# A change to a kernel

A Trainium2 kernel in raw Bass. Each change is traced through the code before it is run; then its result is given, and at the end why.

## The inputs

From the reference program:

~~~python
D_MODEL = 1024
BATCH = 1
SEQ = 1024
DEPTH = 1
DEC_BATCH = 8
DEC_SEQ = 8
PAST_LEN = 2048
PAGE_SIZE = 128
N_HEADS = 8
N_KV_HEADS = 2
REP = N_HEADS // N_KV_HEADS
HEAD_DIM = 64
ATTN_WIDTH = N_HEADS * HEAD_DIM
KV_WIDTH = N_KV_HEADS * HEAD_DIM
WINDOW = 128
ATTN_BLOCK = WINDOW
ROT_DIM = HEAD_DIM // 4
ROPE_THETA = 500000.0
NEG_INF = -1e30
SSM_WIDTH = D_MODEL - ATTN_WIDTH
SSM_GROUP = 16
N_SSM_GROUPS = SSM_WIDTH // SSM_GROUP
SSM_STATE = 64
IN_WIDTH = ATTN_WIDTH + 2 * KV_WIDTH + SSM_WIDTH
PEER_HEADS = 8
N_KEYS = 128
N_EXPERTS = N_KEYS * N_KEYS
PEER_TOPK = 16
PEER_QDIM = 256
PEER_HALF = PEER_QDIM // 2
PEER_CHUNK = 128
RMS_EPS = 1e-5
kernel_name = 'hymba_swa_s5_peer_step'
~~~

The reference program's inputs, by name, type and shape:

~~~text
x_prompt: float32 [1, 1024, 1024]
x_sample: float32 [8, 8, 1024]
cache_k: float32 [1, 8, 128, 2, 64]
cache_v: float32 [1, 8, 128, 2, 64]
state_ssm_re: float32 [1, 8, 32, 64]
state_ssm_im: float32 [1, 8, 32, 64]
norm_mix: float32 [1, 1024]
w_in: float32 [1, 1024, 1280]
b_in: float32 [1, 1280]
attn_sinks: float32 [1, 8]
ssm_lam_re: float32 [1, 32, 64]
ssm_lam_im: float32 [1, 32, 64]
ssm_log_step: float32 [1, 32]
ssm_b_re: float32 [1, 32, 64, 16]
ssm_b_im: float32 [1, 32, 64, 16]
ssm_c_re: float32 [1, 32, 16, 64]
ssm_c_im: float32 [1, 32, 16, 64]
ssm_d: float32 [1, 512]
ssm_w_glu: float32 [1, 512, 512]
ssm_b_glu: float32 [1, 512]
norm_attn_out: float32 [1, 512]
norm_ssm_out: float32 [1, 512]
w_out: float32 [1, 1024, 1024]
norm_ffn: float32 [1, 1024]
peer_w_query: float32 [1, 1024, 2048]
peer_sub_keys: float32 [1, 8, 2, 128, 128]
peer_u: float32 [1, 16384, 1024]
peer_v: float32 [1, 16384, 1024]
norm_final: float32 [1024]
~~~

## The kernel

This version passes the check below. Parts that the changes do not touch are left out, as marked.

~~~python
from contextlib import ExitStack
import concourse.bass as bass
import numpy as np
from concourse import mybir
F32 = mybir.dt.float32
U32 = mybir.dt.uint32
ALU = mybir.AluOpType
ACT = mybir.ActivationFunctionType
AX = mybir.AxisListType
P = 128
D = 1024
KD = D // P
SEQ, NB, DEC = 1024, 8, 8
NS_ROWS = NB * DEC
PT = SEQ // P
ROWS_PAD = (PT + 1) * P
assert 2 * NS_ROWS == P
PAST = 2048
HEADS, KV, REP, HD = 8, 2, 4, 64
# ... lines 20 to 24 left out
GRP, CH, ST = 32, 16, 64
assert PT % 2 == 0
PAIRS = GRP // 2
L = 8
# ... lines 29 to 32 left out
EH, KEYS, TOPK, QH = 8, 128, 16, 128
# ... lines 34 to 41 left out
class Count:
    def __init__(self, sem, step=1):
        self.sem, self.step = sem, step
        self.first = 2 if step == 1 else 1
# ... lines 46 to 48 left out
    def mark(self, ins):
        ins.then_inc(self.sem, 16 if self.step >= 16 else 1)
    def of(self, eng, t):
        if isinstance(t, int) and t + self.first <= 0:
            return
        eng.wait_ge(self.sem, (t + self.first) * self.step)
    def held(self, eng, t):
        self.of(eng, t)
        eng.nop(nofuse=True)
# ... lines 58 to 60 left out
    def mark(self, ins):
        self.n += 1
        ins.then_inc(self.sem, 1)
        return self.n
# ... lines 65 to 67 left out
class Core:
    def __init__(self, nc, ctx, sems):
        self.nc, self.ctx, self.sems = nc, ctx, sems
    def sb(self, name, shape, dt=F32):
        return self.ctx.enter_context(self.nc.sbuf_tensor(name, shape, dt))
# ... lines 73 to 79 left out
    def steps(self, name):
        return Steps(self.sem(name))
def bcast(ap, n, dim):
    shape = list(ap.shape)
    return ap.unsqueeze(dim).to_broadcast(shape[:dim] + [n] + shape[dim:])
def mix_tokens(nc, sems, a, s, shared, par):
    with ExitStack() as ctx:
        c = Core(nc, ctx, sems)
        w_in = c.sb("w_in", [P, KD, IN_W])
        w_top, g_attn, ident, half = shared.w_top, shared.g_attn, shared.ident, shared.half
# ... lines 90 to 100 left out
        qT = c.sb("qT", [P, REP, P])
# ... lines 102 to 115 left out
        X = c.ps("X", [P, 512])
        QK = SC[:, 2:4, :, :].rearrange("p b c n -> p (b c n)")
        SCf = SC[:, :, :, :].rearrange("p b c n -> p (b c n)")
        weights, late = c.sem("weights_in"), c.sem("late_in")
# ... lines 120 to 132 left out
        W_COLS = ((0, 512), (512, U_COL), (U_COL, IN_W))
        def x_is_in(eng, t, p):
            eng.wait_ge(x_in[p], (t - p + 2) * 8)
        def steps(eng, step):
# ... lines 137 to 141 left out
        with nc.Block() as block:
            @block.sync
            def _(sp):
# ... lines 145 to 179 left out
                for b in (2, 0, 1):
                    lo, hi = W_COLS[b]
# ... lines 182 to 249 left out
            def _(act):
                for n in ("ssx_done", "qkT_done", "probs_done", "ptr_act"):
                    k[n].prime(act)
                def squares(t, p):
# ... lines 254 to 383 left out
            def _(pe):
# ... lines 385 to 393 left out
                def project(t):
                    k["xT_done"].of(pe, t)
                    for b in (2, 0, 1):
                        lo, hi = W_COLS[b]
# ... lines 398 to 466 left out
        self.core, self.phase, self.sems = core, phase, {}
# ... lines 468 to 471 left out
def mix_samples(nc, sems, a, s, shared):
    with ExitStack() as ctx:
        c = Core(nc, ctx, sems)
        w_top, g_attn, ident, half = shared.w_top, shared.g_attn, shared.ident, shared.half
        R, NK = NS_ROWS, W + DEC
        qkv = c.sb("qkv_s", [R, U_COL])
        kc, vc, mask, sink = shared.kc, shared.vc, shared.mask_s, shared.sink_s
        xr = c.sb("xr_s", [R, D])
        vn = c.sb("vn", [DEC, NB, P])
        qT = c.sb("qT_s", [P, NB, REP, DEC])
# ... lines 482 to 501 left out
        def back(eng, hf):
            eng.wait_ge(ev["o_out"], 16)
            for b in range(4 * hf, 4 * hf + 4):
                for g in range(KV):
                    src = s["attn_s"][32 * (b % 4):32 * (b % 4) + 32, (2 * g + hf) * HD:(2 * g + hf + 1) * HD]
                    eng.dma_start(at[b * DEC:(b + 1) * DEC, g * 256:(g + 1) * 256].rearrange("i (r d) -> i r d", d=HD),
                                  src.rearrange("(r i) d -> i r d", i=DEC)).then_inc(back_in, 16)
        with nc.Block() as block:
# ... lines 510 to 532 left out
            def _(act):
                act.wait_ge(ev["q_turned"], 1)
                nc.scalar.activation(qT[:], TR[:, 0:REP * R].rearrange("p (r b i) -> p b r i", r=REP, i=DEC), ACT.Copy)
                nc.scalar.activation(kT[:, :, W:NK], TR[:, REP * R:5 * R].rearrange("p (b i) -> p b i", i=DEC),
                                     ACT.Copy).then_inc(ev["qT"], 1)
# ... lines 538 to 542 left out
                nc.scalar.activation(ptb[:].rearrange("p n m -> p (n m)"), KB[:, 0:4, :].rearrange("p n m -> p (n m)"),
                                     ACT.Copy).then_inc(ev["ptb"], 1)
                nc.scalar.activation(ptn[:].rearrange("p n m -> p (n m)"),
                                     KB[0:DEC, 4:8, :].rearrange("p n m -> p (n m)"), ACT.Copy).then_inc(ev["ptn"], 1)
                back(act, 1)
            @block.vector
            def _(dve):
# ... lines 550 to 565 left out
                nc.vector.tensor_tensor(den, rs, es, ALU.add).then_inc(ev["den"], 1)
# ... lines 567 to 570 left out
                nc.vector.tensor_tensor(oS[:], PO[:, 0, 0:4 * HD].rearrange("p (n d) -> p n d", d=HD),
                                        bcast(rden, HD, 2), ALU.mult).then_inc(ev["o_done"], 1)
                dve.wait_ge(xr_in, 16)
                dve.wait_ge(back_in, 16 * NB * KV)
                nc.vector.tensor_tensor_reduce(at2[:], at[:], at[:], 1.0, 0.0, ALU.mult, ALU.add, ss).then_inc(ev["ss"], 1)
# ... lines 576 to 582 left out
                for b in range(2):
                    row = xr[:, 512 * b:512 * b + 512]
# ... lines 585 to 587 left out
            def _(pe):
# ... lines 589 to 596 left out
                pe.wait_ge(ev["qT"], 1)
                pe.wait_ge(ev["kT"], 1)
                for g in range(KV):
                    for b in range(NB):
                        row = 32 * (b % 4)
# ... lines 602 to 614 left out
                for b in range(NB):
                    for g in range(KV):
                        n, row = 2 * g + b // 4, 32 * (b % 4)
# ... lines 618 to 650 left out
class SsmParameters:
# ... lines 652 to 662 left out
        self.h0 = [c.sb(f"h0_{x}", [P, PAIRS, NB]) for x in "ri"]
# ... lines 664 to 668 left out
    def load(self, sp, a):
        sp.dma_start(self.lstep[:], a["log_step"]).then_inc(self.loads, 16)
        for x, part in enumerate(("re", "im")):
# ... lines 672 to 674 left out
            sp.dma_start(self.h0[x][:], a[f"h0_{part}"]).then_inc(self.loads, 16)
# ... lines 676 to 690 left out
    def on_vector(self, nc, dve):
# ... lines 692 to 716 left out
        ab = [PW[i][:, 1, :] for i in range(2)]
# ... lines 718 to 773 left out
        self.ident = c.sb("ident", [P, P])
        self.half = c.sb("minus_half", [P, 1])
def run_ssm(nc, sems, a, s, par):
    with ExitStack() as ctx:
        c = Core(nc, ctx, sems)
        ident = c.sb("ident_c", [P, P])
# ... lines 780 to 785 left out
        WBt, WC, BB, PW, h0, v, T1, T2 = par.WBt, par.WC, par.BB, par.PW, par.h0, par.v, par.T1, par.T2
# ... lines 787 to 803 left out
        with nc.Block() as block:
            @block.sync
            def _(sp):
                sp.dma_start(ident[:], a["ident"]).then_inc(loads, 16)
                sp.dma_start(dsk[:].rearrange("p g c -> p (g c)"), a["d_skip"].to_broadcast([CH, SW])).then_inc(loads, 16)
                sp.dma_start(U2[:], s["u"][0:SEQ, :].rearrange("(c j) n -> c (j n)", j=L)).then_inc(u_in, 16)
                for j in range(L):
                    src = s["u"][SEQ:SEQ + NS_ROWS, :].rearrange("(b j) (g n) -> j b g n", j=L, n=CH)
                    sp.dma_start(Us[:, :, j, :], src[j]).then_inc(us_in, 16)
# ... lines 813 to 846 left out
            def _(act):
                for b in range(8):
                    act.wait_ge(ev["wb_part"], b + 1)
                    nc.scalar.activation(WB[b // 4][:, 4 * (b % 4):4 * (b % 4) + 4, :],
                                         PA[:, b, :].rearrange("p (q n) -> p q n", n=P), ACT.Copy).then_inc(ev["wb"], 1)
                act.wait_ge(u_in, 16)
                nc.scalar.activation(U2g[:].rearrange("p (g j n) -> p j g n", j=L, n=CH),
                                     U2[:].rearrange("p (j g n) -> p j g n", j=L, n=CH), ACT.Copy).then_inc(ev["u_grouped"], 1)
# ... lines 855 to 861 left out
                for b in range(8):
                    act.wait_ge(ev["u_turned"], b + 1)
                    nc.scalar.activation(XT[:, 4 * b:4 * b + 4, 0:CK], PA[:, b, :].rearrange("p (g n) -> p g n", n=CK),
                                         ACT.Copy).then_inc(ev["xt"], 1)
                act.wait_ge(ev["us_turned"], 1)
                nc.scalar.activation(XT[:, :, CK:NC], PA[:, 0, 0:GRP * NB].rearrange("p (g n) -> p g n", n=NB),
                                     ACT.Copy).then_inc(ev["xt"], 1)
                for n in range(12):
# ... lines 870 to 872 left out
                    nc.scalar.activation(BU[x][:, q:q + w, :], PA[:, n % 8, 0:w * NC].rearrange("p (q n) -> p q n", n=NC),
                                         ACT.Copy).then_inc(copied, 1)
                act.wait_ge(toe, 16 * L)
                for b in range(8):
# ... lines 877 to 879 left out
                    nc.scalar.activation(out, PA[0:NB, b, :].rearrange("p (q j n) -> p q j n", q=4, j=L),
                                         ACT.Copy).then_inc(y_copied, 1)
                for b in range(8):
                    act.wait_ge(ev["y_part"], b + 1)
                    out = U2[:].rearrange("p (j q s n) -> p s q j n", j=L, q=PAIRS, s=2)[:, b // 4, 4 * (b % 4):4 * (b % 4) + 4]
                    nc.scalar.activation(out, PA[:, b, :].rearrange("p (q j n) -> p q j n", q=4, j=L),
                                         ACT.Copy).then_inc(y_copied, 1)
            @block.vector
            def _(dve):
# ... lines 889 to 899 left out
                tt(K16[:, :, 0:CH], K16[:, :, 0:CH], dd[:], ALU.add).then_inc(ev["k16"], 1)
# ... lines 901 to 930 left out
            def _(pe):
# ... lines 932 to 939 left out
                for q in range(PAIRS):
                    for h in range(2):
                        rows = slice(h * ST, (h + 1) * ST)
# ... lines 943 to 959 left out
                for n in range(12):
# ... lines 961 to 963 left out
                    for q in range(q0, min(q0 + 3, PAIRS)):
                        for h in range(2):
                            rows = slice(h * ST, (h + 1) * ST)
# ... lines 967 to 972 left out
                def outputs(b, lo, hi, xlo, part):
                    h = b // 4
                    rows = slice(h * ST, (h + 1) * ST)
# ... lines 976 to 991 left out
    def chain(self, eng, t, ins, nop=False):
# ... lines 993 to 1002 left out
def retrieve_experts(nc, sems, a, s):
    with ExitStack() as ctx:
        c = Core(nc, ctx, sems)
# ... lines 1006 to 1013 stand in the diff
        wq = c.sb("wq", [P, EH, KD, 2 * QH])
        keys = c.sb("keys", [QH, HC, KEYS])
        w_bot = c.sb("w_bot", [P, SW // P, D])
# ... lines 1017 to 1019 left out
        qT = glu_and_queries[:, KD * P:].rearrange("p (k n) -> p k n", n=P)
        b_glu = c.sb("b_glu", [P, SW])
        g_ffn = c.sb("g_ffn", [P, D])
# ... lines 1023 to 1042 stand in the diff
        cand = yT_and_cand[:, 0:EH * NCAND].rearrange("p (h n) -> p h n", n=NCAND)
        cid = z_and_cid[:, 0:EH * NCAND].rearrange("p (h n) -> p h n", n=NCAND)
        best = c.sb("best", [P, EH, KS])
        pos = c.sb("pos", [P, EH, KS], U32)
        pos_f = c.sb("pos_f", [P, EH, KS])
        idx_f = c.sb("idx_f", [P, EH, KS])
        idx = c.sb("idx", [P, NSLOT], U32)
# ... lines 1050 to 1062 stand in the diff
        ZS = c.ps("ZS", [P, 2, 512])
        OP = c.ps("OP", [P, 2, 512])
        acc = ACC[:].rearrange("p b n -> p (b n)")
        weights, keys_in = c.sem("weights_e"), c.sem("keys_in")
        early, bottom = c.sem("weights_e1"), c.sem("weights_e2")
        y_in, xr_in, glu_in = c.count("y_in", 16), c.count("xr_in", 16), c.count("glu_in", 16)
        stored = c.sem("stored_e")
# ... lines 1070 to 1076 stand in the diff
        uv_in = [c.sem(f"uv_in{i}") for i in range(RING)]
        dots = c.sem("dots_done")
        pv = c.sem("v_used")
        gelus, wgts, diags = c.sem("gelus"), c.sem("weights_done"), c.sem("diags_done")
        dch = PerTile(c.sem("dve_steps_e"), DVE_STEPS)
        def row_is_in(eng, t, s_):
# ... lines 1083 to 1103 stand in the diff
                def load_y(t):
                    k["yn_turned"].held(sp, t - 1)
                    y_in.mark(sp.dma_start(y[:], s["y_ssm"][bass.ts(t, P), :]))
# ... lines 1107 to 1112 left out
                def out(t, n):
                    k["out_ready"].held(sp, t)
                    dst = a["y"][bass.ts(t, P), :] if n == P else a["y"][SEQ:SEQ + n, :]
                    sp.dma_start(dst, xo[0:n, :]).then_inc(stored, 16)
                    sp.wait_ge(stored, (t + 1) * 16)
                    sp.nop(nofuse=True)
                    sp.sem_inc(k["out_stored"].sem, 1)
# ... lines 1120 to 1122 left out
                sp.dma_start(ident[:], a["ident"]).then_inc(early, 16)
                load_glu(0)
                sp.dma_start(b_glu[:], a["b_glu"].to_broadcast([P, SW])).then_inc(early, 16)
                sp.dma_start(g_ssm[:], a["g_ssm"]).then_inc(early, 16)
                sp.dma_start(w_bot[:], a["w_out"][AW:D, :].rearrange("(k p) n -> p k n", p=P)).then_inc(bottom, 16)
                sp.dma_start(g_ffn[:], a["g_ffn"].to_broadcast([P, D])).then_inc(bottom, 16)
# ... lines 1129 to 1137 stand in the diff
                with sp.Fori(0, PT - 1) as t:
                    load_xr(t + 1)
                    load_y(t + 2)
# ... lines 1141 to 1146 left out
            def _(pool):
                def gather(t, s_):
                    pool.wait_ge(pv, t * NSLOT + s_ + 1)
                    pool.nop(nofuse=True)
                    pool.indirect_dma_start(
                        out=ring[:, s_ % RING, :], out_offset=None, in_=a["uv_table"],
                        in_offset=bass.IndirectOffsetOnAxis(ap=idx[:, s_:s_ + 1], axis=0)
                        ).then_inc(uv_in[s_ % RING], 16)
                def retrieve(turn, t):
                    if turn != "first":
                        k["idx_ready"].held(pool, t)
                    for s_ in range(slots_of(turn)):
                        if turn == "first" and s_ % KS == 0:
                            pool.wait_ge(first["idx"], s_ // KS + 1)
# ... lines 1161 to 1170 left out
            def _(act):
                A = nc.scalar.activation
                def flat(x):
                    return x.rearrange("p b n -> p (b n)")
                def prepare(t, h, j):
                    at = (h, j)
                    if at == (0, 3):
                        y_in.of(act, t)
                        k["y_gelu"].mark(A(y[:], y[:], ACT.Gelu))
                    elif at == (0, 6):
                        k["y_turned"].of(act, t)
                        k["yT_done"].mark(A(flat(yT[:]), TQ[:, 0, :], ACT.Copy))
                    elif at == (0, 14):
                        k["zb_done"].of(act, t)
                        k["gate_y"].mark(A(z[:], z[:], ACT.Sigmoid))
                    elif at == (1, 6):
                        k["ms_y_done"].of(act, t)
                        k["sd_y_done"].mark(A(sd_y, ms_y, ACT.Sqrt))
                    elif at == (2, 9):
                        k["ms_x_done"].of(act, t)
                        k["sd_x_done"].mark(A(sd_x, ms_x, ACT.Sqrt))
                    elif at == (3, 2):
                        k["xn_turned"].of(act, t)
                        A(flat(xnT[:, 0:4, :]), TQ[:, 0, :], ACT.Copy)
                        k["xnT_done"].mark(A(flat(xnT[:, 4:8, :]), TQ[:, 1, :], ACT.Copy))
                    elif at in ((3, 8), (3, 12), (4, 4), (4, 8)):
                        n = "abcd"[((3, 8), (3, 12), (4, 4), (4, 8)).index(at)]
                        b = n in "bd"
                        k[f"q_{n}"].of(act, t)
                        k[f"qT_{n}"].mark(A(flat(qT[:, 4 * b:4 * b + 4, :]), TQ[:, int(b), :], ACT.Copy))
# ... lines 1201 to 1207 stand in the diff
                    elif at == (6, 12):
                        k["nmax_done"].of(act, t)
                        for e in range(EH):
                            ins = A(ex[:, e, :], best[:, e, :], ACT.Exp, bias=nmax[:, e:e + 1], accum_out=esum[:, e:e + 1])
                        k["ex_done"].mark(ins)
                def first_queries(e):
                    i, b = 2 * (e % 4), e % 2
                    act.wait_ge(first["q"], e + 1)
                    A(flat(qT[:, i:i + 2, :]), TQ[:, b, 0:2 * P], ACT.Copy).then_inc(first["qT"], 1)
                def first_scores(e):
                    i, b = 2 * (e % 4), e % 2
                    act.wait_ge(first["s"], e + 1)
                    if e >= 4:
                        act.wait_ge(first["topped"], e - 3)
                    A(flat(S[:, i:i + 2, :]), ZS[:, b, 0:2 * KEYS], ACT.Copy).then_inc(first["S"], 1)
                def first_gates(e):
# ... lines 1224 to 1234 stand in the diff
                    A(act_w[:, cols], dot[:, cols], ACT.Gelu).then_inc(gelus, 1)
                def weigh(t, s_):
                    if isinstance(t, int) and t == 0:
                        if s_ % KS == 0:
                            act.wait_ge(first["gate"], s_ // KS + 1)
# ... lines 1240 to 1242 left out
                        k["gate_rest"].of(act, t)
                    act.wait_ge(gelus, t * (NSLOT // BATCH) + s_ // BATCH + 1)
                    for n in range(s_, s_ + BATCH):
# ... lines 1246 to 1303 stand in the diff
                retrieve("eighth", PT - 1)
                retrieve("samples", PT)
            @block.vector
            def _(dve):
                V = nc.vector
                turn_now = [None]
                def dch_(ins, nop=False):
                    dch.chain(dve, turn_now[0], ins, nop)
# ... lines 1312 to 1326 left out
                def prepare(t, h, j):
# ... lines 1328 to 1340 left out
                    elif at == (1, 13):
                        k["yn_turned"].of(dve, t)
                        k["ynT_done"].mark(V.tensor_tensor(yT[:], TQ[:, 0, :].rearrange("p (k n) -> p k n", n=P),
                                                           bcast(g_ssm[:], P, 2), ALU.mult))
# ... lines 1345 to 1351 stand in the diff
                        k["xr_done"].of(dve, t)
                        k["ms_x_done"].mark(V.tensor_scalar(ms_x, ss_x, 1.0 / D, EPS, ALU.mult, ALU.add))
# ... lines 1354 to 1356 left out
                        k["xn_done"].mark(V.scalar_tensor_tensor(xn_next[:], xr[:], rs_x, g_ffn[:], ALU.mult, ALU.mult))
# ... lines 1358 to 1375 left out
                        k["nmax_done"].mark(V.tensor_scalar(nmax[:], best[:, :, 0:1].rearrange("p h o -> p (h o)"), -1.0, None, ALU.mult))
                        k["nmax_done"].of(dve, t)
                    elif at == (6, 14) or (h == 7 and j <= 12 and j % 2 == 0):
# ... lines 1379 to 1381 left out
                        dch_(V.tensor_reduce(idx_f[:, e, :], match, AX.X, ALU.add))
                    elif at == (7, 13):
# ... lines 1384 to 1395 stand in the diff
                        dve.wait_ge(first["S"], e + 1)
                        dve.nop(nofuse=True)
                        for n in range(2):
                            best16(top_v[:, e, n, :], top_i[:, e, n, :], S[:, i + n, :])
# ... lines 1400 to 1406 stand in the diff
                        dch_(pairwise(top_f[:, head], cid[:, head], ALU.add), True)
                        best16(best[:, e, :], pos[:, e, :], cand[:, e, :])
                        V.tensor_copy(pos_f[:, e, :], pos[:, e, :])
                        dch_(V.tensor_scalar(nmax[:, head], best[:, e, 0:1], -1.0, None, ALU.mult))
                        dve.sem_inc(first["nmax"], 1)
                    elif piece == "C":
# ... lines 1413 to 1440 stand in the diff
                    k["acc_taken"].mark(V.tensor_copy(xo[0:n, :], acc[0:n, :]))
                    k["acc_taken"].of(dve, t)
# ... lines 1443 to 1478 left out
                for piece in "ABC":
                    first_head(0, piece)
# ... lines 1481 to 1492 stand in the diff
                dch.loop_begins(1)
                with dve.Fori(1, PT - 1) as t:
# ... lines 1495 to 1500 left out
            def _(pe):
                def prepare(t, h, j):
                    at = (h, j)
# ... lines 1504 to 1509 stand in the diff
                    elif at == (0, 9):
                        k["yT_done"].of(pe, t)
                        k["S_b"].of(pe, t - 1)
                        glu_in.of(pe, t)
                        for n in range(SW // P):
                            ins = nc.tensor.matmul(ZS[:, 0, :], yT[:, n, :], w_glu[:, n, :], start=(n == 0), stop=(n == SW // P - 1))
# ... lines 1516 to 1521 stand in the diff
                    elif at in ((2, 1), (2, 3)):
                        b = int(at == (2, 3))
# ... lines 1524 to 1558 left out
                def first_queries(e):
                    pe.wait_ge(wq_in[e], 16)
                    if e >= 2:
                        pe.wait_ge(first["qT"], e - 1)
                    for i in range(2):
                        for n in range(KD):
                            ins = nc.tensor.matmul(TQ[:, e % 2, i * P:(i + 1) * P], wq[:, e, n, i * QH:(i + 1) * QH],
                                                   xnT[:, n, :], start=(n == 0), stop=(n == KD - 1))
                    ins.then_inc(first["q"], 1)
                def first_scores(e):
                    pe.wait_ge(first["qT"], e + 1)
# ... lines 1570 to 1580 stand in the diff
                    for b in range(2):
# ... lines 1582 to 1600 stand in the diff
                for h in range(3):
                    for j in range(KS):
                        if (h, j) == (2, 0):
                            pe.wait_ge(bottom, 16 * 2)
# ... lines 1605 to 1614 stand in the diff
                retrieve("first", 0)
                with pe.Fori(1, PT - 1) as t:
# ... lines 1617 to 1635 left out
def host_layout(x):
    f = {n: np.ascontiguousarray(np.asarray(v)) for n, v in x.items()}
    rows = np.zeros((ROWS_PAD, D), np.float32)
# ... lines 1639 to 1642 left out
    pos[SEQ:SEQ + NS_ROWS] = np.tile(PAST + np.arange(DEC), NB)
# ... lines 1644 to 1651 left out
        before = np.where((key > q) & (t > 0), 0, off)
# ... lines 1653 to 1655 left out
    def pairs(v):
        v = v.reshape(PAIRS, 2, ST, *v.shape[2:])
        return np.ascontiguousarray(np.moveaxis(v, 0, 2).reshape(2 * ST, PAIRS, *v.shape[3:]))
# ... lines 1659 to 1665 stand in the diff
        "g_attn": np.ascontiguousarray(f["norm_attn_out"].reshape(AW // P, P).T),
        "g_ssm": np.ascontiguousarray(f["norm_ssm_out"].reshape(SW // P, P).T),
# ... lines 1668 to 1695 left out
def kernel(**inputs):
# ... lines 1697 to 1707 left out
    def groups(v):
# ... lines 1709 to 1720 left out
~~~

## The check

Each version is built for the chip and then run in the instruction-level simulator with its race detector on. The run must end, and the outputs must be finite and agree with the reference within bounds. A version can fail by a data race, a semaphore race, a deadlock, NaN or inf, wrong values, a read of memory that it has not written, or a refusal by the build. The simulator fills memory that was never written with NaN and refuses most reads of bytes that still belong to an earlier tile. The race detector takes semaphore waits and drains, with what follows from them, as order. Queue order serves between TensorE's matmuls and transposes, except in the row-tile case below; on another engine it does not order a compute instruction's write after an earlier compute instruction's read, whatever the distance. It also counts as data races, when nothing orders them, two engines on one PSUM bank and 32-partition quadrant, reads included; two matmuls from different row tiles of one tiling mode into one bank and quadrant; and two Pool instructions in which different Q7 cores both read or both write the same 16 partitions, the cores being counted from each operand's start partition. A wait on an engine's compute instruction covers its earlier compute instructions. Most reads of SBUF or PSUM bytes last written under another tensor's name are refused, padding included.

## Change 1, to the kernel above

~~~diff
--- before.py
+++ after.py
@@ -1006,8 +1006,10 @@
         KS, NSLOT, RING, DG, BATCH, LEAD = TOPK, EH * TOPK, 8, 4, 2, 3
         EARLY = 6 * KS
         DVE_STEPS = 130
-        CATCH_UP = 40
         HC = 2 * EH
+        GROUPS = 2
+        GT = P // GROUPS
+        SPREAD = NSLOT - KS + 9
         BLOCKS = ((0, 2, 16), (2, 4, 5), (4, 8, 3), (8, 16, 1))
         NCAND = sum((a1 - a0) * b for a0, a1, b in BLOCKS)
         LOWEST = float(np.finfo(np.float32).min)
@@ -1023,20 +1025,21 @@
         g_fin = c.sb("g_fin", [P, D])
         g_ssm = c.sb("g_ssm", [P, SW // P])
         ident = c.sb("ident_d", [P, P])
-        fold = c.sb("fold", [P, P])
+        stack = c.sb("stack", [P, P // GROUPS])
+        spread = c.sb("spread", [P, GROUPS, P])
         place = c.sb("place", [P, NCAND])
         ring = c.sb("uv_ring", [P, RING, 2 * D])
         xr = c.sb("xr", [P, D])
         xn_next = c.sb("xn_next", [P, D])
-        xn = c.sb("xn", [P, D])
-        xo = c.sb("xo", [P, D])
+        xn = c.sb("xn", [P, GROUPS, D])
         S = c.sb("S", [P, EH, KEYS])
+        xo = S[:].rearrange("p h n -> p (h n)")
         y = c.sb("y", [P, SW])
         z_and_cid = c.sb("z_and_cid", [P, SW])
         yT_and_cand = c.sb("yT_and_cand", [P, SW])
         z = z_and_cid
         yT = yT_and_cand[:].rearrange("p (k n) -> p k n", n=P)
-        dg = c.sb("dg", [P, DG, P])
+        dg = c.sb("dg", [P, DG, GT])
         top_v = c.sb("top_v", [P, EH, 2, KS])
         top_i = c.sb("top_i", [P, EH, 2, KS], U32)
         top_f = c.sb("top_f", [P, EH, 2, KS])
@@ -1050,13 +1053,12 @@
         ex = c.sb("ex", [P, EH, KS])
         gate = c.sb("gate", [P, NSLOT])
         dot = c.sb("dot", [P, NSLOT])
-        act_w = c.sb("act_w", [P, NSLOT])
-        wgt = c.sb("wgt", [P, NSLOT])
+        act_w = wgt = dot
         stat = c.sb("stat_e", [P, 16])
         nmax, esum = c.sb("nmax", [P, EH]), c.sb("esum", [P, EH])
         match = S[:].rearrange("p h n -> p (h n)")[:, 0:KS * NCAND].rearrange("p (k n) -> p k n", n=NCAND)
-        first_match = xo[:, 0:KS * NCAND].rearrange("p (k n) -> p k n", n=NCAND)
-        squares = S[:].rearrange("p h n -> p (h n)")
+        first_match = xr[:, 0:KS * NCAND].rearrange("p (k n) -> p k n", n=NCAND)
+        squares = xn_next[:]
         (ss_y, ms_y, sd_y, rs_y, ss_x, ms_x, sd_x, rs_x, ss_o, ms_o, sd_o, rs_o) = (stat[:, i:i + 1] for i in range(12))
         ACC = c.ps("ACC", [P, 2, 512])
         TQ = c.ps("TQ", [P, 2, 512])
@@ -1070,7 +1072,7 @@
         k = {n: c.count(n) for n in (
             "y_gelu y_turned yT_done z_done zb_done gate_y sd_y_done yn_done yn_turned ynT_done bot_done xr_done "
             "sd_x_done xn_done xn_turned xnT_done q_a q_b q_c q_d qT_a qT_b qT_c qT_d s_a s_b S_a S_b topped_a topped_b "
-            "idx_ready idx_rest nmax_done ex_done gate_ready gate_rest xn_taken acc_begun acc_taken "
+            "idx_ready idx_rest nmax_done ex_done gate_ready gate_rest xn_spread_a xn_spread_b xn_taken_a xn_taken_b acc_begun acc_taken "
             "ss_o_done ms_y_done ms_x_done ms_o_done sd_o_done out_ready out_stored").split()}
         first = {n: c.sem(f"first_{n}") for n in "q qT s S topped nmax ex idx gate".split()}
         wq_in = [c.sem(f"wq_in{e}") for e in range(EH)]
@@ -1083,21 +1085,22 @@
             eng.wait_ge(uv_in[s_ % RING], t * (16 * NSLOT // RING) + 16 * (s_ // RING + 1))
         def slots_of(turn):
             return NSLOT // 2 if turn == "samples" else NSLOT
+        def first_steps(s_):
+            for s0, i0, s1, i1 in ((46, 0, 58, 48), (58, 48, 80, 80), (80, 80, 116, 128), (116, 128, 128, 144)):
+                if s_ <= s1:
+                    return max(0, i0 + (s_ - s0) * (i1 - i0) // (s1 - s0))
         def prepared(turn, t, s_):
             h, j = divmod(s_, KS)
             if turn == "samples":
                 return []
             if turn == "first":
-                if s_ < CATCH_UP:
-                    return []
-                steps = NSLOT + KS
-                lo, hi = ((n - CATCH_UP) * steps // (NSLOT - CATCH_UP) for n in (s_, s_ + 1))
+                lo, hi = first_steps(s_), first_steps(s_ + 1)
                 return [(1 + i // NSLOT, i % NSLOT // KS, i % KS) for i in range(lo, hi)]
             if h < EH - 1:
                 return [(t + 1, h + 1, j)]
             return [(t + 2, 0, j)] if turn == "steady" else []
-        FIRST_HEADS = {2 * e - 1 + 3 * (e - 2) + 2 * i: (e, "BCD"[i]) for e in (2, 3) for i in range(3)}
-        FIRST_HEADS |= {13 + 7 * (e - 4) + 2 * i: (e, "ABCD"[i]) for e in range(4, EH) for i in range(4)}
+        FIRST_HEADS = {5 * e - 2 + 2 * i: (e, "BCD"[i]) for e in (1, 2, 3) for i in range(3)}
+        FIRST_HEADS |= {18 + 7 * (e - 4) + 2 * i: (e, "ABCD"[i]) for e in range(4, EH) for i in range(4)}
         with nc.Block() as block:
             @block.sync
             def _(sp):
@@ -1129,9 +1132,10 @@
                 sp.dma_start(wq[:, 0].rearrange("p k n -> p (k n)"), a["w_query"][0]).then_inc(wq_in[0], 16)
                 sp.dma_start(keys[:].rearrange("d c n -> d (c n)"), a["keys"]).then_inc(keys_in, 16)
                 sp.dma_start(place[:], a["place"].to_broadcast([P, NCAND])).then_inc(keys_in, 16)
+                sp.dma_start(spread[:].rearrange("p g n -> p (g n)"), a["spread"]).then_inc(keys_in, 16)
                 for e in range(1, EH):
                     sp.dma_start(wq[:, e].rearrange("p k n -> p (k n)"), a["w_query"][e]).then_inc(wq_in[e], 16)
-                sp.dma_start(fold[:], a["fold"]).then_inc(weights, 16)
+                sp.dma_start(stack[:], a["stack"]).then_inc(weights, 16)
                 sp.dma_start(g_fin[:], a["g_final"].to_broadcast([P, D])).then_inc(weights, 16)
                 load_y(1)
                 load_glu(1)
@@ -1201,7 +1205,9 @@
                     elif at in ((3, 15), (5, 0)):
                         n = "ab"[at == (5, 0)]
                         k[f"s_{n}"].of(act, t)
-                        if n == "b":
+                        if n == "a":
+                            k["out_stored"].of(act, t - 2)
+                        else:
                             k["topped_a"].of(act, t)
                         A(flat(S[:, 0:4, :]), ZS[:, 0, :], ACT.Copy)
                         k[f"S_{n}"].mark(A(flat(S[:, 4:8, :]), ZS[:, 1, :], ACT.Copy))
@@ -1224,11 +1230,11 @@
                     act.wait_ge(first["nmax"], e + 1)
                     A(ex[:, e, :], best[:, e, :], ACT.Exp, bias=nmax[:, e:e + 1],
                       accum_out=esum[:, e:e + 1]).then_inc(first["ex"], 1)
-                def take_rows(t):
-                    k["xn_done"].of(act, t)
+                def take_rows(t, g):
+                    k[f"xn_spread_{'ab'[g]}"].of(act, t)
                     if not isinstance(t, int) or t > 0:
-                        act.wait_ge(dots, t * NSLOT)
-                    k["xn_taken"].mark(A(xn[:], xn_next[:], ACT.Copy))
+                        act.wait_ge(dots, t * NSLOT - 1 + g)
+                    k[f"xn_taken_{'ab'[g]}"].mark(A(xn[:, g, :], flat((OP, TQ)[g][:]), ACT.Copy))
                 def activate(t, s_):
                     cols = slice(s_, s_ + BATCH)
                     act.wait_ge(dots, t * NSLOT + s_ + BATCH)
@@ -1246,58 +1252,58 @@
                         ins = A(wgt[:, n:n + 1], gate[:, n:n + 1], ACT.Copy, scale=act_w[:, n:n + 1])
                     ins.then_inc(wgts, 1)
                     act.wait_ge(wgts, t * (NSLOT // BATCH) + s_ // BATCH + 1)
-                def diagonal(t, s_, diag):
+                def diagonal(t, s_):
                     act.wait_ge(pv, t * NSLOT + s_ + 1 + RING - DG)
-                    A(dg[:, s_ % DG, :], diag[:], ACT.Copy, scale=wgt[:, s_:s_ + 1]).then_inc(diags, 1)
+                    A(dg[:, s_ % DG, :], stack[:], ACT.Copy, scale=wgt[:, s_:s_ + 1]).then_inc(diags, 1)
                 def root_out(t, n):
                     k["ms_o_done"].of(act, t)
                     k["sd_o_done"].mark(A(sd_o[0:n], ms_o[0:n], ACT.Sqrt))
                 def retrieve(turn, t):
-                    diag = fold if turn == "samples" else ident
                     for b in range(BATCH, slots_of(turn), BATCH):
+                        last = b + BATCH == slots_of(turn) and turn != "samples"
+                        if last:
+                            take_rows(t + 1, 0)
                         activate(t, b)
-                        if b + BATCH == slots_of(turn) and turn != "samples":
-                            take_rows(t + 1)
+                        if last:
+                            take_rows(t + 1, 1)
                         weigh(t, b)
                         for s_ in range(b, b + BATCH):
-                            diagonal(t, s_, diag)
+                            diagonal(t, s_)
                             if turn == "first" and FIRST_HEADS.get(s_, ("", ""))[1] == "B":
                                 first_gates(FIRST_HEADS[s_][0])
                             for prep in prepared(turn, t, s_):
                                 prepare(*prep)
                     if turn != "samples":
-                        begin(t + 1, fold if turn == "eighth" else ident)
+                        begin(t + 1)
                     root_out(t, NS_ROWS if turn == "samples" else P)
-                def begin(t, diag):
+                def begin(t):
                     activate(t, 0)
                     weigh(t, 0)
                     for s_ in range(BATCH):
-                        diagonal(t, s_, diag)
+                        diagonal(t, s_)
                 for n in ("y_gelu yT_done gate_y sd_y_done sd_x_done xnT_done qT_a qT_b qT_c qT_d S_a S_b ex_done "
-                          "xn_taken sd_o_done").split():
+                          "xn_taken_a xn_taken_b sd_o_done").split():
                     k[n].prime(act)
                 act.wait_ge(early, 48)
                 for h in range(3):
                     for j in range(KS):
                         prepare(0, h, j)
                 prepare(0, 3, 2)
-                first_queries(0)
-                first_scores(0)
-                first_queries(1)
-                take_rows(0)
-                first_scores(1)
-                first_queries(2)
-                first_scores(2)
+                for e in range(3):
+                    first_queries(e)
+                    first_scores(e)
                 first_gates(0)
                 for e in range(3, EH):
                     first_queries(e)
                     first_scores(e)
+                    if e == 4:
+                        take_rows(0, 0)
+                take_rows(0, 1)
                 act.wait_ge(first["qT"], EH)
                 act.wait_ge(first["S"], EH)
                 for n in ("qT_a", "qT_b", "qT_c", "qT_d", "S_a", "S_b", "ex_done"):
                     act.sem_inc(k[n].sem, 1)
-                begin(0, ident)
-                first_gates(1)
+                begin(0)
                 retrieve("first", 0)
                 with act.Fori(1, PT - 1) as t:
                     retrieve("steady", t)
@@ -1345,7 +1351,8 @@
                     elif at == (2, 6):
                         k["bot_done"].of(dve, t)
                         xr_in.of(dve, t)
-                        k["xn_taken"].of(dve, t - 1)
+                        k["xn_taken_a"].of(dve, t - 1)
+                        k["xn_taken_b"].of(dve, t - 1)
                         V.tensor_tensor(xr[:, 0:512], OP[:, 0, :], xr[:, 0:512], ALU.add)
                         dch_(V.tensor_tensor(xr[:, 512:D], OP[:, 1, :], xr[:, 512:D], ALU.add))
                         k["xr_done"].mark(V.tensor_tensor_reduce(xn_next[:], xr[:], xr[:], 1.0, 0.0, ALU.mult, ALU.add, ss_x))
@@ -1384,12 +1391,28 @@
                         k["ex_done"].of(dve, t)
                         dch_(V.reciprocal(esum[:], esum[:]))
                         if isinstance(t, int) and t == PT:
-                            take(0, NS_ROWS, 0, 0, EH // 2)
-                            gates, picks = take(NS_ROWS, P, 0, EH // 2, EH // 2)
+                            k["gate_ready"].mark(take_gates(0, EH, 1))
+                            k["idx_ready"].mark(take_picks(0, EH, 1))
                         else:
-                            gates, picks = take(0, P, 0, 0, EARLY // KS)
-                        k["gate_ready"].mark(gates)
-                        k["idx_ready"].mark(picks)
+                            k["gate_ready"].mark(take_gates(0, EARLY // KS))
+                            k["idx_ready"].mark(take_picks(0, EARLY // KS))
+                def units(x, j, h0, h1, groups):
+                    lo, hi = (h * KS * groups // GROUPS for h in (h0, h1))
+                    return x[GT * j:GT * (j + 1), lo:hi].rearrange("p (h q g) -> p g h q", g=groups, q=KS // GROUPS)
+                def take_picks(h0, h1, groups=GROUPS):
+                    for j in range(GROUPS):
+                        for g in range(groups):
+                            src = idx_f[GT * g:GT * (g + 1), h0:h1, :].rearrange("p h (q j) -> p j h q", j=GROUPS)[:, j]
+                            ins = V.tensor_copy(units(idx, j, h0, h1, groups)[:, g], src)
+                    return ins
+                def take_gates(h0, h1, groups=GROUPS):
+                    for j in range(GROUPS):
+                        for g in range(groups):
+                            rows = slice(GT * g, GT * (g + 1))
+                            src = ex[rows, h0:h1, :].rearrange("p h (q j) -> p j h q", j=GROUPS)[:, j]
+                            ins = V.tensor_tensor(units(gate, j, h0, h1, groups)[:, g], src,
+                                                  bcast(esum[rows, h0:h1], KS // GROUPS, 2), ALU.mult)
+                    return ins
                 def first_head(e, piece):
                     head, i = slice(e, e + 1), 2 * (e % 4)
                     if piece == "A":
@@ -1400,7 +1423,7 @@
                         dve.sem_inc(first["topped"], 1)
                     elif piece == "B":
                         if e == 0:
-                            dve.wait_ge(keys_in, 16 * 2)
+                            dve.wait_ge(keys_in, 16 * 3)
                         dch_(V.tensor_copy(top_f[:, head], top_i[:, head]))
                         dch_(V.tensor_scalar(top_f[:, head, 0, :], top_f[:, head, 0, :], float(KEYS), None, ALU.mult))
                         pairwise(top_v[:, head], cand[:, head], ALU.add)
@@ -1413,28 +1436,21 @@
                         dch_(V.tensor_tensor(first_match, bcast(place[:], KS, 1), bcast(pos_f[:, e, :], NCAND, 2), ALU.is_equal))
                         dch_(V.tensor_tensor(first_match, first_match, bcast(cid[:, e, :], KS, 1), ALU.mult))
                         dch_(V.tensor_reduce(idx_f[:, e, :], first_match, AX.X, ALU.add))
-                        V.tensor_copy(idx[:, KS * e:KS * (e + 1)], idx_f[:, e, :]).then_inc(first["idx"], 1)
+                        take_picks(e, e + 1).then_inc(first["idx"], 1)
                     else:
                         dve.wait_ge(first["ex"], e + 1)
                         dch_(V.reciprocal(esum[:, head], esum[:, head]))
-                        V.tensor_tensor(gate[:, KS * e:KS * (e + 1)], ex[:, e, :],
-                                        esum[:, head].to_broadcast([P, KS]), ALU.mult).then_inc(first["gate"], 1)
-                def take(lo, hi, to, h0, n):
-                    cols = slice(KS * to, KS * (to + n))
-                    gates = V.tensor_tensor(gate[lo:hi, cols].rearrange("p (h k) -> p h k", k=KS), ex[lo:hi, h0:h0 + n, :],
-                                            bcast(esum[lo:hi, h0:h0 + n], KS, 2), ALU.mult)
-                    picks = V.tensor_copy(idx[lo:hi, cols].rearrange("p (h k) -> p h k", k=KS), idx_f[lo:hi, h0:h0 + n, :])
-                    return gates, picks
+                        take_gates(e, e + 1).then_inc(first["gate"], 1)
                 def take_rest(t):
-                    gates, picks = take(0, P, EARLY // KS, EARLY // KS, EH - EARLY // KS)
-                    k["gate_rest"].mark(gates)
-                    k["idx_rest"].mark(picks)
+                    k["gate_rest"].mark(take_gates(EARLY // KS, EH))
+                    k["idx_rest"].mark(take_picks(EARLY // KS, EH))
                 def product(t, s_):
-                    if s_ == 0:
-                        k["xn_taken"].held(dve, t)
+                    g = 0 if isinstance(t, int) and t == PT else s_ % GROUPS
+                    if s_ < GROUPS:
+                        k[f"xn_taken_{'ab'[s_]}"].held(dve, t)
                     row_is_in(dve, t, s_)
                     row = ring[:, s_ % RING, 0:D]
-                    V.tensor_tensor_reduce(row, row, xn[:], 1.0, 0.0, ALU.mult, ALU.add, dot[:, s_:s_ + 1]).then_inc(dots, 1)
+                    V.tensor_tensor_reduce(row, row, xn[:, g, :], 1.0, 0.0, ALU.mult, ALU.add, dot[:, s_:s_ + 1]).then_inc(dots, 1)
                 def sum_out(t, n, used):
                     k["out_stored"].of(dve, t - 1)
                     dve.wait_ge(pv, used + RING)
@@ -1481,12 +1497,9 @@
                 for e in range(1, 4):
                     first_head(e, "A")
                 first_head(0, "D")
-                first_head(1, "B")
                 dve.wait_ge(weights, 16 * 2)
                 for s_ in range(LEAD):
                     product(0, s_)
-                first_head(1, "C")
-                first_head(1, "D")
                 for n in ("topped_a", "topped_b", "nmax_done", "idx_ready", "gate_ready", "idx_rest", "gate_rest"):
                     dve.sem_inc(k[n].sem, 1)
                 retrieve("first", 0)
@@ -1504,6 +1517,7 @@
                     if at == (0, 4):
                         k["y_gelu"].of(pe, t)
                         k["xnT_done"].of(pe, t - 1)
+                        k["xn_taken_b"].of(pe, t - 2 if not isinstance(t, int) or t > 1 else t - 1)
                         for n in range(SW // P):
                             ins = nc.tensor.transpose(TQ[:, 0, n * P:(n + 1) * P], y[:, n * P:(n + 1) * P], ident[:])
                         k["y_turned"].mark(ins)
@@ -1516,6 +1530,8 @@
                         k["z_done"].mark(ins)
                     elif at == (1, 11):
                         k["yn_done"].of(pe, t)
+                        k["xn_taken_a"].of(pe, t - 1)
+                        k["xn_taken_b"].of(pe, t - 1)
                         for n in range(SW // P):
                             ins = nc.tensor.transpose(TQ[:, 0, n * P:(n + 1) * P], y[:, n * P:(n + 1) * P], ident[:])
                         k["yn_turned"].mark(ins)
@@ -1570,11 +1586,17 @@
                     if e >= 2:
                         pe.wait_ge(first["S"], e - 1)
                     if e == 0:
-                        pe.wait_ge(keys_in, 16 * 2)
+                        pe.wait_ge(keys_in, 16 * 3)
                     for i in range(2):
                         ins = nc.tensor.matmul(ZS[:, e % 2, i * KEYS:(i + 1) * KEYS], qT[:, 2 * (e % 4) + i, :],
                                                keys[:, 2 * e + i, :], start=True, stop=True)
                     ins.then_inc(first["s"], 1)
+                def spread_rows(t, g):
+                    k["xn_done"].of(pe, t)
+                    for b in range(2):
+                        ins = nc.tensor.matmul((OP, TQ)[g][:, b, :], spread[:, g, :],
+                                               xn_next[:, 512 * b:512 * b + 512], start=True, stop=True)
+                    k[f"xn_spread_{'ab'[g]}"].mark(ins)
                 def begin(t):
                     k["xr_done"].of(pe, t)
                     k["acc_taken"].of(pe, t - 1)
@@ -1582,19 +1604,29 @@
                         ins = nc.tensor.matmul(ACC[:, b, :], ident[:], xr[:, 512 * b:512 * b + 512],
                                                start=True, stop=False)
                     k["acc_begun"].mark(ins)
-                def add_v(t, s_, last):
-                    pe.wait_ge(diags, t * NSLOT + s_ + 1)
+                def add_v(t, s_, groups, last):
+                    pe.wait_ge(diags, t * NSLOT + s_ + BATCH)
                     for b in range(2):
-                        ins = nc.tensor.matmul(ACC[:, b, :], dg[:, s_ % DG, :], ring[:, s_ % RING, D + 512 * b:D + 512 * b + 512],
-                                               start=False, stop=last)
-                    ins.then_inc(pv, 1)
+                        for n in range(s_, s_ + BATCH):
+                            g = n % groups
+                            ins = nc.tensor.matmul(ACC[GT * g:GT * (g + 1), b, :], dg[:, n % DG, :],
+                                                   ring[:, n % RING, D + 512 * b:D + 512 * b + 512],
+                                                   start=False, stop=last and n >= s_ + BATCH - groups)
+                            if b:
+                                ins.then_inc(pv, 1)
                 def retrieve(turn, t):
                     begin(t)
-                    for s_ in range(slots_of(turn)):
-                        add_v(t, s_, s_ == slots_of(turn) - 1)
-                        for prep in prepared(turn, t, s_):
-                            prepare(*prep)
-                for n in ("y_turned z_done yn_turned bot_done xn_turned q_a q_b q_c q_d s_a s_b acc_begun").split():
+                    for b in range(0, slots_of(turn), BATCH):
+                        add_v(t, b, 1 if turn == "samples" else GROUPS, b + BATCH == slots_of(turn))
+                        for s_ in range(b, b + BATCH):
+                            for prep in prepared(turn, t, s_):
+                                prepare(*prep)
+                            if s_ == SPREAD and turn != "samples":
+                                if turn != "eighth":
+                                    k["yT_done"].of(pe, t + 2)
+                                for g in range(GROUPS):
+                                    spread_rows(t + 1, g)
+                for n in ("xn_spread_a xn_spread_b y_turned z_done yn_turned bot_done xn_turned q_a q_b q_c q_d s_a s_b acc_begun").split():
                     k[n].prime(pe)
                 pe.sem_inc(pv, RING)
                 pe.wait_ge(early, 48)
@@ -1605,10 +1637,15 @@
                         prepare(0, h, j)
                 k["xnT_done"].of(pe, 0)
                 first_queries(0)
+                first_scores(0)
+                pe.wait_ge(keys_in, 16 * 3)
                 for e in range(1, EH):
                     first_queries(e)
-                    first_scores(e - 1)
-                first_scores(EH - 1)
+                    if e == 1:
+                        spread_rows(0, 0)
+                    first_scores(e)
+                pe.wait_ge(first["qT"], EH)
+                spread_rows(0, 1)
                 pe.wait_ge(first["s"], EH)
                 for n in ("q_a", "q_b", "q_c", "q_d", "s_a", "s_b"):
                     pe.sem_inc(k[n].sem, 1)
@@ -1659,7 +1696,8 @@
     cols = np.concatenate([np.arange(AW).reshape(KV, REP, HD).transpose(1, 0, 2).ravel(), np.arange(AW, IN_W)])
     out = {
         "x": rows, "rope": rope, "mask": mask, "mask_s": mask_s,
-        "ident": np.eye(P, dtype=np.float32), "fold": np.tile(np.eye(P // 2, P, dtype=np.float32), (2, 1)),
+        "ident": np.eye(P, dtype=np.float32), "stack": np.tile(np.eye(P // 2, dtype=np.float32), (2, 1)),
+        "spread": np.einsum("gh,ij,c->hjgci", np.eye(2), np.eye(P // 2), np.ones(2)).reshape(P, 2 * P).astype(np.float32),
         "minus_half": np.full((P, 1), -0.5, np.float32),
         "w_in": f["w_in"][0][:, cols], "b_in": f["b_in"].reshape(1, IN_W)[:, cols],
         "g_mix": np.ascontiguousarray(f["norm_mix"].reshape(KD, P).T),
~~~

### Trace

1. The diff in order:
- Constants: CATCH_UP goes; GROUPS=2, GT=64 and SPREAD=121 arrive.
- Buffers: `fold` becomes `stack` [128,64] and `spread` [128,2,128]. `xn` becomes [128,2,1024], `dg` 64 columns wide, and `xo` a view of S.
- Aliases: `act_w = wgt = dot`; `first_match` moves from `xo` to `xr[:, 0:KS*NCAND]`; `squares` moves to `xn_next`.
- Semaphores: `xn_spread_a/b` and `xn_taken_a/b` replace `xn_taken`.
- Schedules: `first_steps` and a new FIRST_HEADS.
- SP: a third `keys_in` load, and a `stack` load on `weights`.
- ACT: an `out_stored(t-2)` wait before S, split `take_rows`, no diag argument.
- DVE: `take_picks` and `take_gates` in 64-row blocks, product on `xn[:, g, :]`.
- PE: `xn_taken` waits before TQ reuse, `spread_rows` through OP and TQ, paired `add_v` into half of ACC's partitions, new prologue order.
- Host: `stack` and `spread` arrays.

2. Layout of slots. `units` with groups=2 sends slot 16h+2q+g, partition 64j+i, to token 64g+i, choice 2q+j. The source `idx_f[GT*g:GT*(g+1), h0:h1, :]` split as (q j) gives the same choice, shape [64,h,8] on both sides. In `take_gates` both SBUF inputs use `rows`, so they start in one quadrant. For the samples, groups=1: lo,hi = 0,64, and the 64 columns hold h=8, q=8. The shapes agree.

3. The spread matrix. Row 64h+j, column (g,c,i) is one for g=h and i=j, so output partition 64c+i is token 64g+i. Product slot s_ uses g = s_%2, or 0 for the samples. `stack.T` sums partitions i and 64+i into ACC rows 64g+i. `dg` has 64 columns and the output has 64 partitions starting at 0 or 64, a legal column tile. Contraction is 128 rows throughout, so there are no row tiles to collide. The arithmetic is right.

4. Does `add_v` fit the ring of four diagonals? For s_=0 it waits for diags 2. ACT's diagonal(3) needs pv >= 3+1+8-4 = 8, the primed value; diagonal(4) needs 9, which comes when slot 0 is used. For s_=126 the wait is t*128+128, and diagonal(127) needs slot 123 used, which the preceding pairs did. Each n raises pv once, at b=1, after its b=0 matmul. This closes.

5. Can `dot` be overwritten while ACT still uses it as `wgt`? Product (t+1, s_) waits through `row_is_in` for a gather that waited for pv of slot s_-8 of that turn. PE raises pv only after the diags of the earlier turn, so every read of the old column is over. Within a turn, gelu waits for dots, weigh for gelus, and diagonal follows the wait on wgts. This closes.

6. `spread_rows(t+1)` at slot 121: PE has the diags to 122, and ACT reaches `take_rows(t+1, 0)` only at b=126. It waits for dots t'*128-1, that is, slot 126 of the old turn, the last even slot; the second half waits for all 128. No cycle appears. The final schedule entry, `first_steps(128)`, lands in `s_ <= 128` and gives 144 steps, the full NSLOT+KS. For s_ up to 46, max(0, negative) or zero gives no step.

7. `xo` as a view of S: the next S_a for tile t waits for `out_stored(t-2)`, and output t-2 is the last one placed in S before tile t's scores in turn t-1. `squares` in `xn_next` is written in `sum_out` after `pv, used+RING`, and PE read `xn_next` at slot 121 before those pv increments. Both close on the printed lines.

8. `first_match` in `xr`. NCAND = 2*16+2*5+4*3+8*1 = 62, so it covers columns 0 to 991 of 1024. Who still needs these bytes? Preparation (2,6) builds tile 0's residual there: `V.tensor_tensor(xr[:, 0:512], OP[:, 0, :], xr[:, 0:512], ALU.add)`. The PE's `begin(0)` reads it: `nc.tensor.matmul(ACC[:, b, :], ident[:], xr[:, 512 * b:512 * b + 512], start=True`. On PE that call is inside `retrieve("first", 0)`, after all eight `first_queries`/`first_scores`, and its waits are `xr_done(0)` and `acc_taken(-1)`.

9. When does DVE write? In the prologue, `for piece in "ABC": first_head(0, piece)` includes piece C, whose first printed instruction is `V.tensor_tensor(first_match, bcast(place...)...)` with no wait on `acc_begun`. Could `begin(0)` come earlier? ACT's `first_scores(5)` waits for `topped` >= 2, which needs `first_head(1, "A")`, issued on DVE after head 0's C. PE needs all eight scores before `begin(0)`. So head 0's match overwrites the residual of tile 0 before it enters ACC.

10. The later heads: FIRST_HEADS gives head 1 pieces B, C, D at slots 3, 5, 7; head 2 C at 10; head 7 C at 18+21+4 = 43. Does the C write of head 1 wait for PE's `begin(0)`? Products up to slot 7 need gathers allowed by pv primed to 8, so none needs PE progress of the turn. ACT's `first_gates(1)` follows diagonal(3), allowed by pv 8 as well. Nothing printed orders DVE's C(1) writes against the PE reads in `begin(0)`; `xr_done` precedes both. That is an unordered write and read of `xr`.

11. The same bytes have another writer: SP's `load_xr(t + 1)` with t=0 fills `xr` for tile 1 in its first loop trip. Its body is left out, but the diff leaves it unchanged, and the old version had no `first_match` in `xr` to guard against. The DVE writes of heads 2 to 7, until slot 43, therefore have no printed order against that DMA either. DVE's own lines 1443 to 1478 are left out; a wait there on `acc_begun` is not shown, and it could not repair step 9.

12. Remaining places: `keys_in` has three loads and every wait is 48, `weights` still two, and `spread` is written before PE uses it: `first_scores(0)` waits for 48. `spread_rows(0,1)` writes TQ only after qT reached 8. They close.

13. Ranking: tile 0's residual is lost on every schedule (step 9), which only a comparison of outputs would show. Before that, during the run, the detector should meet the unordered accesses to `xr`: DVE's match of head 1 against PE's `begin(0)`, and later matches against the load of tile 1. The forecast is a data race, with wrong values behind it.

Verdict before the run: it fails with a data race (chance of passing: 4 in 100).

### Result

The version failed with a data race.

~~~text
RaceCondition: Single-core race (core 0)
WRITE(xr) without proper synchronization with prior op READ(xr) which is PE instruction #1418, but this WRITE is only synchronized with PE instructions through #1417.
Prior Instruction I-11545 :  PE Matmult wait:S[acc_taken]>=1 out=[dt.float32@ACC_set:[[1024, 128], [1, 512]]] in=[dt.float32@xr_set:[[1024, 128], [1, 512]], dt.float32@ident_d_set:[[128, 128], [1, 128]]] start_tensor_calc=True stop_tensor_calc=False tile_size=(128, 128) tile_position=(0, 0) 
Current Instruction I-8333 : DVE TensorTensor out=[dt.float32@xr_set:[[1024, 128], [1, 992]]] in=[dt.float32@place_set:[[62, 128], [0, 16], [1, 62]], dt.float32@pos_f_set+16:[[128, 128], [1, 16], [0, 62]]] op=AluOpType.is_equal  update:S[dve_steps_e]++1
~~~

## Trying a fix

Step 10 found it: DVE's `is_equal` I-8333 writes 992 columns of `xr`; PE instruction #1418, I-11545 with `acc_taken`>=1, is `begin(0)`'s read, synchronized only through #1417. Steps 9 and 11 add lost values and the load, so matches need scratch outside `xr`: idle `xn`, then `xn_next`.

~~~diff
--- before.py
+++ after.py
@@ -1058,5 +1058,6 @@
         nmax, esum = c.sb("nmax", [P, EH]), c.sb("esum", [P, EH])
         match = S[:].rearrange("p h n -> p (h n)")[:, 0:KS * NCAND].rearrange("p (k n) -> p k n", n=NCAND)
-        first_match = xr[:, 0:KS * NCAND].rearrange("p (k n) -> p k n", n=NCAND)
+        first_match = [m.rearrange("p (k n) -> p k n", n=NCAND)
+                       for m in (xn[:, 1, 0:KS * NCAND], xn_next[:, 0:KS * NCAND])]
         squares = xn_next[:]
         (ss_y, ms_y, sd_y, rs_y, ss_x, ms_x, sd_x, rs_x, ss_o, ms_o, sd_o, rs_o) = (stat[:, i:i + 1] for i in range(12))
@@ -1434,7 +1435,8 @@
                         dve.sem_inc(first["nmax"], 1)
                     elif piece == "C":
-                        dch_(V.tensor_tensor(first_match, bcast(place[:], KS, 1), bcast(pos_f[:, e, :], NCAND, 2), ALU.is_equal))
-                        dch_(V.tensor_tensor(first_match, first_match, bcast(cid[:, e, :], KS, 1), ALU.mult))
-                        dch_(V.tensor_reduce(idx_f[:, e, :], first_match, AX.X, ALU.add))
+                        hit = first_match[min(e, 1)]
+                        dch_(V.tensor_tensor(hit, bcast(place[:], KS, 1), bcast(pos_f[:, e, :], NCAND, 2), ALU.is_equal))
+                        dch_(V.tensor_tensor(hit, hit, bcast(cid[:, e, :], KS, 1), ALU.mult))
+                        dch_(V.tensor_reduce(idx_f[:, e, :], hit, AX.X, ALU.add))
                         take_picks(e, e + 1).then_inc(first["idx"], 1)
                     else:
~~~

Head 0 matches in `xn[:, 1]` before `take_rows(0, 1)`, which follows ACT's wait for `topped` 4. Later heads use `xn_next` after product 1 waited for `xn_taken_b`, hence after both spreads; head 7 ends at slot 43, before tile 1's (2, 6). No space or count is added. The risks are the left-out body of `chain`, on which the release of head 0's scratch likely rests, and a second race hidden behind the first. Chance of passing: 80 in 100.

The patched version passed the check.

The run confirms the cause: with the matches outside `xr` the version passes; it was not run on a chip. The patch cures the fault and adds no wait; the change keeps its layout and schedule. The two scratch places were tested only together. "head 7 ends at slot 43" holds for its match; its piece D is at 45. That `chain` releases head 0's scratch was a marked guess; its body stays unseen.

## Why change 1 failed

The message gives the rule: a write must be synchronized with an earlier read of the same bytes on another engine. `xr_done` orders both accesses after the residual was made, but not the write after the read. Before the change the match lay in `xo`, so it did not write `xr`.

A chip would be harmed. PE's score 7 needs ACT's `first_scores(5)`, which needs `topped` 2, signalled after head 0's piece C. So head 0's match destroys tile 0's residual before `begin(0)` reads it on every schedule. That follows from the code; the wrong values were not run.

The trace in hindsight. The forecast was right. Step 10 decided it and named the reported pair; step 9 rightly adds the certain overwrite by head 0.

Step 6 is false in "For s_ up to 46 ... gives no step": `first_steps(46)` is 0 but `first_steps(47)` is 4, so slot 46 runs four steps; only slots to 45 run none.

Step 5 is false in "pv of slot s_-8 of that turn" for s_ below 8: the gather then waits for slot s_+120 of the turn before. Its conclusion holds, since that slot's diagonal follows column s_'s diagonal on ACT.

Step 7 says too much in "Both close on the printed lines": no printed line writes `squares`, so its place in `sum_out` after the wait on `pv` is an inference.

Step 11 rested on the left-out `load_xr` body; that second race was never reported, and the patched version has no match in `xr` for it to arise. The result settles step 11's doubt over the left-out DVE lines for head 1: they hold no wait that orders its write after PE's read.

To carry over. When a change moves scratch onto a live buffer, list every value held there at each scratch write, prologue included, and find the waits or drains that put the last use of each value before that write, and the last use of the scratch before the next write there.
